# A change to a kernel

A Trainium2 kernel in raw Bass. Each change is traced through the code before it is run; then its result is given, and at the end why.

## The inputs

From the reference program:

~~~python
D_MODEL = 1024
BATCH = 1
SEQ = 512
DEPTH = 1
CHUNK = 64
MIX_W = D_MODEL
GLA_HEADS = 4
GLA_DV = MIX_W // 2 // GLA_HEADS
GLA_DK = GLA_DV // 2
GLA_QK_W = GLA_HEADS * GLA_DK
GLA_V_W = GLA_HEADS * GLA_DV
GLA_RANK = 16
GLA_GATE_NORM = 16.0
ATT_HEADS = 8
ATT_DH = (MIX_W - GLA_V_W) // ATT_HEADS
ATT_W = ATT_HEADS * ATT_DH
BAND_CHUNKS = 8
BAND = (BAND_CHUNKS + 1) * CHUNK
REL_CLIP = 128
PEER_HEADS = 8
N_KEYS = 128
N_EXPERTS = N_KEYS * N_KEYS
PEER_DK = 256
PEER_TOPK = 16
PEER_BLOCK = 128
PLE_DIM = 256
RMS_EPS = 1e-6
SPLIT_SIZES = (GLA_QK_W, GLA_QK_W, GLA_V_W, GLA_RANK, GLA_V_W, ATT_W, ATT_W, ATT_W)
SPLIT_POINTS = tuple(int(v) for v in np.cumsum(SPLIT_SIZES)[:-1])
IN_W = sum(SPLIT_SIZES)
kernel_name = 'hybrid_gla_bandattn_peer_ple'
_drawn_inputs = setup_inputs
def setup_inputs(seed: int = 0) -> dict:
    key = jax.random.key(seed)
    ks = jax.random.split(key, 20)
    nrm = jax.random.normal
    D = D_MODEL
    return {
        'x': nrm(ks[0], (BATCH, SEQ, D), jnp.float32),
        'p': nrm(ks[1], (DEPTH, BATCH, SEQ, PLE_DIM), jnp.float32),
        'norm_mix': 1.0 + 0.02 * nrm(ks[2], (DEPTH, D), jnp.float32),
        'w_in': nrm(ks[3], (DEPTH, D, IN_W), jnp.float32) * D ** -0.5,
        'gla_gate_w2': nrm(ks[4], (DEPTH, GLA_RANK, GLA_QK_W), jnp.float32) * GLA_RANK ** -0.5,
        'gla_gate_b': 0.1 * nrm(ks[5], (DEPTH, GLA_QK_W), jnp.float32),
        'gla_head_norm': 1.0 + 0.02 * nrm(ks[6], (DEPTH, GLA_DV), jnp.float32),
        'rel_bias': 0.1 * nrm(ks[7], (DEPTH, ATT_HEADS, 2 * REL_CLIP + 1), jnp.float32),
        'w_out': nrm(ks[8], (DEPTH, MIX_W, D), jnp.float32) * MIX_W ** -0.5,
        'norm_ffn': 1.0 + 0.02 * nrm(ks[9], (DEPTH, D), jnp.float32),
        'peer_wq': nrm(ks[10], (DEPTH, D, PEER_HEADS * PEER_DK), jnp.float32) * D ** -0.5,
        'peer_subkeys': nrm(ks[11], (DEPTH, PEER_HEADS, 2, N_KEYS, PEER_DK // 2), jnp.float32) * (PEER_DK // 2) ** -0.5,
        'peer_u': nrm(ks[12], (DEPTH, N_EXPERTS, D), jnp.float32) * D ** -0.5,
        'peer_v': nrm(ks[13], (DEPTH, N_EXPERTS, D), jnp.float32) * PEER_HEADS ** -0.5,
        'norm_ple': 1.0 + 0.02 * nrm(ks[14], (DEPTH, D), jnp.float32),
        'w_ple_gate': nrm(ks[15], (DEPTH, D, D), jnp.float32) * D ** -0.5,
        'w_ple': nrm(ks[16], (DEPTH, PLE_DIM, D), jnp.float32) * PLE_DIM ** -0.5,
        'final_norm': 1.0 + 0.02 * nrm(ks[17], (D,), jnp.float32),
    }
def setup_inputs(seed=0):
    import zlib
    import numpy as np
    out = dict(_drawn_inputs(seed))
    spreads = {}
    factors = {'gla_head_norm': 3.385,
     'rel_bias': 4.03,
     'norm_ple': 193.778,
     'final_norm': 23.755,
     'norm_ffn': 3.591}
    for name, (base, spread) in spreads.items():
        noise = np.random.default_rng([zlib.crc32(name.encode()), seed]).standard_normal(out[name].shape)
        drawn = base * np.exp(spread * noise) if base else spread * noise
        out[name] = __import__('jax').numpy.asarray(drawn.astype(out[name].dtype))
    for name, factor in factors.items():
        out[name] = (out[name] * factor).astype(out[name].dtype)
    return out
~~~

## The kernel

This version passes the check below. Parts that the changes do not touch are left out, as marked.

~~~python
import concourse.bass as bass
from concourse import mybir
from contextlib import ExitStack, contextmanager
F32 = mybir.dt.float32
F32R = mybir.dt.float32r
I32 = mybir.dt.int32
U32 = mybir.dt.uint32
ALU = mybir.AluOpType
ACT = mybir.ActivationFunctionType
AX = mybir.AxisListType
P = 128
SEQ, D = 512, 1024
NT, ND = SEQ // P, D // P
CHUNK = 64
NCH = SEQ // CHUNK
GLA_HEADS, GLA_DK, GLA_DV, RANK = 4, 64, 128, 16
# ... lines 17 to 24 left out
UQ, UK, UV, UG, UAQ, UAK, UAV = 0, 2, 4, 8, 12, 16, 20
# ... lines 26 to 32 left out
    def sem(self, name):
        self.names.append(name)
        again = self.names.count(name)
        self.used.append(self.nc.alloc_semaphore(name if again == 1 else f"{name}_{again}"))
        return self.used[-1]
    @contextmanager
    def stage(self):
        before, self.used = self.used, []
        with ExitStack() as mem:
            yield mem
        self.nc.clear_and_free_semaphores(self.used)
        self.nc.all_engine_barrier()
        self.used = before
    def keep(self, name, shape, dt):
        return self.ctx.enter_context(self.nc.sbuf_tensor(name, shape, dt))
class Chain:
    def __init__(self, eng, sem):
        self.eng, self.sem, self.n = eng, sem, 0
    def step(self, ins):
        self.n += 1
        ins.then_inc(self.sem, 1)
        return self.n
    def wait(self, n=None):
        self.eng.wait_ge(self.sem, self.n if n is None else n)
def three_pass(nc, out, ah, al, bh, bl, first, final, skip=False):
# ... lines 58 to 64 left out
        self.ssq, self.rms, self.rstd = [mem.enter_context(nc.sbuf_tensor(f"{n}_{tag}", [P, NT], F32))
                                         for n in ("ssq", "rms", "rstd")]
        self.s_ssq, self.s_rms, self.s_rstd, self.s_xn = [c.sem(f"{n}_{tag}") for n in ("ssq", "rms", "rstd", "xn")]
# ... lines 68 to 83 left out
        self.nc, self.c, self.src, self.banks = c.nc, c, src, banks
        self.s_tr, self.s_hi, self.s_lo = c.sem(f"flipped_{tag}"), c.sem(f"flip_high_{tag}"), c.sem(f"flip_low_{tag}")
# ... lines 86 to 106 left out
class RowWeights:
# ... lines 108 to 111 left out
        self.nc, self.stage = nc, stage
# ... lines 113 to 130 left out
    def product(self, pe, c, out, half, t, made):
        for d in range(ND):
# ... lines 133 to 136 left out
            tok = slice(t * P, (t + 1) * P)
# ... lines 138 to 140 left out
class Columns:
    def __init__(self, c, mem, tag, source):
        nc = c.nc
        self.nc, self.c, self.source = nc, c, source
        self.stage = [mem.enter_context(nc.sbuf_tensor(f"wst_{tag}{i}", [P, ND, P], F32)) for i in range(4)]
# ... lines 146 to 148 left out
        self.s_hi, self.s_lo, self.s_pe, self.s_out = [c.sem(f"{n}_{tag}") for n in ("whi", "wlo", "prod", "stored")]
# ... lines 150 to 167 left out
    def load(self, sp, n, r, fills, cols=P):
# ... lines 169 to 171 left out
    def high(self, act, n, r, fills, cols=P):
# ... lines 173 to 177 left out
    def low(self, pool, n, r, fills, cols=P):
# ... lines 179 to 181 left out
    def product(self, pe, ps, n, r, cols=P, part=(0, ND)):
# ... lines 183 to 191 left out
    def keep(self, dve, ps, n, r, dst):
        dve.wait_ge(self.s_pe, n + 1)
        self.nc.vector.tensor_scalar(dst, ps, 1.0, None, ALU.mult).then_inc(self.s_out, 1)
def start(c, cols, x, gain_src, rel_bias, table):
    nc = c.nc
    with c.stage() as mem:
        gain = mem.enter_context(nc.sbuf_tensor("gain_mix", [P, D], F32))
        XN = c.MIX
        bank = [mem.enter_context(nc.psum_tensor(f"sb{i}", [P, SEQ], F32)) for i in range(4)]
        norm, flip = Norm(c, mem, "mix", gain[:]), Flip(c, "mix", XN, bank)
# ... lines 202 to 205 left out
            def _(sp):
                for t in range(NT):
                    sp.dma_start(c.H[:, t, :], x[0, t * P:(t + 1) * P, :]).then_inc(s_x[t], 16)
                sp.dma_start(gain[:], gain_src).then_inc(s_g, 16)
                Columns.tiles(sp, lambda n, r, fills: cols.load(sp, n, r, fills), 0, 4)
                sp.dma_start(table[:], rel_bias.broadcast_to([P, ATT_HEADS, 2 * REL_CLIP + 1])).then_inc(s_t, 16)
                sp.wait_ge(s_t, 16)
            @block.gpsimd
            def _(pool):
                nc.gpsimd.memset(c.ident[:], 0.0).then_inc(s_id, 1)
                pool.wait_ge(s_id, 1)
                nc.gpsimd.affine_select(out=c.ident[:], in_=c.ident[:], compare_op=ALU.not_equal, fill=1.0, base=0,
                                        pattern=[[-1, P]], channel_multiplier=1).then_inc(s_id, 1)
                Columns.tiles(pool, lambda n, r, fills: cols.low(pool, n, r, fills), 0, 2)
            @block.tensor
            def _(pe):
                pe.wait_ge(s_id, 2)
                for t in range(NT):
                    pe.wait_ge(norm.s_xn, t + 1)
                    flip.transpose(pe, t)
# ... lines 226 to 251 left out
def attention_inputs(c, cols, table):
    nc = c.nc
    W = 3 * P
    rows = nc.dram_tensor("rev_tables", (P, ATT_HEADS, W), F32, kind="Internal").ap()
    with c.stage() as mem:
        rev = mem.enter_context(nc.sbuf_tensor("rev", [P, ATT_HEADS, W], F32))
        ps = [mem.enter_context(nc.psum_tensor(f"pa{i}", [P, SEQ], F32)) for i in range(2)]
        s_rev, s_out, s_in = c.sem("table_reversed"), c.sem("table_stored"), c.sem("bias_loaded")
        with nc.Block() as block:
            @block.sync
            def _(sp):
# ... lines 263 to 265 left out
                src = bass.AP(tensor=rows.tensor, offset=P - 1, ap=[[ATT_HEADS * W - 1, P], [W, ATT_HEADS], [1, 2 * P]])
# ... lines 267 to 270 left out
            def _(dve):
                nc.vector.tensor_copy(rev[:, :, P - 1:W - 1], table[:, :, 2 * REL_CLIP:0:-1]).then_inc(s_rev, 1)
                nc.vector.tensor_copy(rev[:, :, 0:P - 1], table[:, :, 2 * REL_CLIP:2 * REL_CLIP + 1]
                                      .broadcast_to([P, ATT_HEADS, P - 1])).then_inc(s_rev, 1)
                nc.vector.tensor_copy(rev[:, :, W - 1:W], table[:, :, 0:1]).then_inc(s_rev, 1)
                cols.tiles(dve, lambda n, r, fills: cols.keep(dve, ps[r % 2][:], n, r, c.PROJ[:, bass.ds(
                    in_unit(n) * SEQ, SEQ)]), 0, ATT_TILES)
            @block.scalar
            def _(act):
                cols.tiles(act, lambda n, r, fills: cols.high(act, n, r, fills), 2, ATT_TILES + 2)
            @block.gpsimd
            def _(pool):
                cols.tiles(pool, lambda n, r, fills: cols.low(pool, n, r, fills), 2, ATT_TILES + 2)
                pool.wait_ge(s_in, 16)
                nc.gpsimd.memset(c.BIAS[0:CHUNK, :, P + CHUNK:2 * P], NEG)
# ... lines 286 to 317 stand in the diff
    with c.stage() as mem:
        def sb(name, shape, dt=F32):
            return mem.enter_context(nc.sbuf_tensor(name, shape, dt))
        w2 = sb("gate_w2", [RANK, GLA_HEADS * GLA_DK])
        b = sb("gate_b", [P, NP])
        hn = sb("head_norm", [P, GLA_DV])
# ... lines 324 to 330 left out
        dm = sb("dm", [P, NP, SEQ])
        decay = sb("decay", [P, NP, NCH])
        KS = sb("KS", [P, NP, NT, P])
        AT = sb("AT", [P, GLA_HEADS, NT, P])
# ... lines 335 to 340 stand in the diff
        bank = [mem.enter_context(nc.psum_tensor(f"gb{i}", [P, SEQ], F32)) for i in range(8)]
        s_in, s_set = c.sem("gla_loaded"), c.sem("gla_consts")
        s_z, s_zmin, s_ln, s_d = c.sem("gla_z"), c.sem("gla_zmin"), c.sem("gla_ln"), c.sem("gla_diffs")
        s_e, s_a, s_v = c.sem("gla_exps"), c.sem("gla_act"), c.sem("gla_dve")
        s_qk, s_k4 = c.sem("gla_qk"), c.sem("gla_k4")
# ... lines 346 to 352 stand in the diff
            @block.sync
            def _(sp):
                sp.dma_start(w2[:], ins["gla_gate_w2"][0]).then_inc(s_in, 16)
                with nc.allow_non_contiguous_dma(reason="1 KiB of gate bias, once"):
                    sp.dma_start(b[:], ins["gla_gate_b"][0].rearrange("(m p) -> p m", p=P)).then_inc(s_in, 16)
                sp.dma_start(hn[:], ins["gla_head_norm"].broadcast_to([P, GLA_DV])).then_inc(s_in, 16)
            @block.gpsimd
            def _(pool):
# ... lines 361 to 363 left out
                nc.gpsimd.memset(AT[:], 0.0).then_inc(s_set, 1)
                for m in range(NP):
                    nc.gpsimd.memset(SS[:, m, 0, :], 0.0).then_inc(s_set, 1)
                pool.wait_ge(s_set, 4 + NP)
                nc.gpsimd.memset(chunks(starts[:])[:, :, 0:1], 0.0).then_inc(s_set, 1)
                nc.gpsimd.affine_select(out=maskf[:], in_=maskf[:], compare_op=ALU.is_ge, fill=0.0, base=0,
# ... lines 370 to 383 stand in the diff
                        last = nc.tensor.matmul(bank[h][:, t * P:(t + 1) * P], k1[r:r + GLA_DK, m, t * P:(t + 1) * P],
                                                q1[r:r + GLA_DK, m, t * P:(t + 1) * P], start=True, stop=True)
                    last.then_inc(s_at, 1)
                for m in range(NP):
# ... lines 388 to 392 left out
                pe.wait_ge(s_kss, NP)
# ... lines 394 to 404 left out
                for t in range(NT):
# ... lines 406 to 418 left out
                    last.then_inc(s_o, 1)
            @block.scalar
            def _(act):
                act.wait_ge(s_in, 48)
                ch = Chain(act, s_a)
                for m in range(NP):
                    act.wait_ge(s_z, m + 1)
                    ch.step(nc.scalar.activation(k1[:, m, :], bank[4 + m][:], ACT.Abs, bias=b[:, m:m + 1]))
                ch.wait()
                ch.step(nc.scalar.activation(k1[:], k1[:], ACT.Exp, scale=-1.0))
# ... lines 429 to 434 stand in the diff
                nc.scalar.activation(k1[:], dm[:], ACT.Exp, scale=-g).then_inc(s_e, 1)
                nc.scalar.activation(q2[:], cum[:], ACT.Exp, scale=g).then_inc(s_e, 1)
                act.wait_ge(s_d, 4)
                nc.scalar.activation(k4[:], k4[:], ACT.Exp, scale=g).then_inc(s_e, 1)
# ... lines 439 to 453 stand in the diff
                ch = Chain(dve, s_v)
                dve.wait_ge(s_in, 48)
                for m in range(NP):
                    dve.wait_ge(s_a, m + 1)
# ... lines 458 to 463 stand in the diff
                    ch.step(nc.vector.tensor_tensor(q1[:, m, :], q1[:, m, :], k1[:, m, :], ALU.subtract))
                ch.wait()
                for m in range(NP):
                    ch.step(nc.vector.tensor_tensor_scan(cum[:, m, :], starts[:], q1[:, m, :], 0.0, ALU.mult, ALU.add))
                ch.wait()
                for m in range(NP):
                    x = chunks(cum[:, m, :])
                    nc.vector.tensor_tensor(chunks(dm[:, m, :]), x, x[:, :, CHUNK // 2:CHUNK // 2 + 1]
                                            .broadcast_to([P, NCH, CHUNK]), ALU.subtract).then_inc(s_d, 1)
# ... lines 473 to 476 left out
                Q, K = [c.PROJ[:, u * SEQ:(u + NP) * SEQ].rearrange("p (m t) -> p m t", m=NP) for u in (UQ, UK)]
# ... lines 478 to 489 left out
                for h in range(GLA_HEADS):
# ... lines 491 to 493 left out
                    nc.vector.copy_predicated(AT[:, h, :, :], mask[:].unsqueeze(1).broadcast_to([P, NT, P]),
                                              bank[h][:].rearrange("p (t i) -> p t i", t=NT)).then_inc(s_ats, 1)
                for m in range(NP):
                    dve.wait_ge(s_ks, m + 1)
                    nc.vector.tensor_copy(KS[:, m, :, :], bank[6 + m][:].rearrange("p (t i) -> p t i", t=NT)).then_inc(s_kss, 1)
                dve.wait_ge(s_a, NP + 1 + NP)
                for n in range(NCH - 1):
                    for m in range(NP):
                        i = n * NP + m
                        dve.wait_ge(s_kv, i + 1)
                        if n:
                            dve.wait_ge(s_s, i - 1)
# ... lines 506 to 536 stand in the diff
    N = len(steps)
    scale = ATT_DH ** -0.5
    V0 = 2 * GLA_HEADS * GLA_DV
    with c.stage() as mem:
        def sb(name, shape, dt=F32):
            return mem.enter_context(nc.sbuf_tensor(name, shape, dt))
# ... lines 543 to 552 left out
        s_pv, s_o, s_ri = (c.sem("att_" + n) for n in ("pv", "out", "rinv"))
# ... lines 554 to 561 left out
        with nc.Block() as block:
            @block.tensor
            def _(pe):
# ... lines 565 to 573 left out
                def flip(i):
# ... lines 575 to 609 left out
            def _(dve):
# ... lines 611 to 626 left out
                def keep(i):
                    t, h = steps[i]
                    dve.wait_ge(s_pt, i + 1)
                    if i >= 2:
                        dve.wait_ge(s_pv, i - 1)
                    nc.vector.tensor_copy(pt[i % 2][:, 0:(t + 1) * P], ps_t[i % 2][:, 0:(t + 1) * P]).then_inc(s_pts, 1)
# ... lines 633 to 647 left out
                for i in range(N + 3):
# ... lines 649 to 652 left out
                    for n, half in work(i):
                        if half == 1:
                            rank = n == IN_TILES - 1
                            dst = c.GLR[:] if rank else c.PROJ[:, in_unit(n) * SEQ:(in_unit(n) + 1) * SEQ]
# ... lines 657 to 671 left out
            def _(pool):
                for n in range(ATT_TILES + 2, IN_TILES):
                    cols.low(pool, n, n % 4, n // 4 + 1, width(n))
            @block.sync
            def _(sp):
                for n in range(ATT_TILES + 4, IN_TILES):
                    cols.load(sp, n, n % 4, n // 4 + 1, width(n))
def mixer_output(c, w_out, gain_src, cols):
    nc = c.nc
    HALF = D // 2
    with c.stage() as mem:
        gain = mem.enter_context(nc.sbuf_tensor("gain_ffn", [P, D], F32))
        bank = [mem.enter_context(nc.psum_tensor(f"mb{i}", [P, SEQ], F32)) for i in range(8)]
        staging = [c.SC[:, j].rearrange("p u n -> p (u n)")[:, 0:D] for j in range(4)]
        mixed, flip, norm = Flip(c, "att", c.MIX, bank[0:4]), Flip(c, "ffn", c.MIX, bank[4:8]), \
            Norm(c, mem, "ffn", gain[:])
        w = RowWeights(c, mem, "out", w_out, staging)
        s_g, s_o, s_add = c.sem("gain_ffn_loaded"), c.sem("out_made"), c.sem("out_added")
        units = [(half, t) for half in range(2) for t in range(NT)]
# ... lines 691 to 694 left out
            def _(sp):
                for n in range(4):
                    w.load(sp, n)
                sp.dma_start(gain[:], gain_src).then_inc(s_g, 16)
                for n in range(4, w.N):
                    w.load(sp, n)
                cols.tiles(sp, lambda n, r, fills: cols.load(sp, n, r, fills), 0, 4)
# ... lines 702 to 732 left out
            def _(pool):
                for n in range(w.N):
                    w.low(pool, n)
                cols.tiles(pool, lambda n, r, fills: cols.low(pool, n, r, fills), 0, 2)
# ... lines 737 to 753 left out
    U, G = 2 * PH, PH // 2
    with c.stage() as mem:
        keys = mem.enter_context(nc.sbuf_tensor("keys", [P, U, P], F32))
        ps = [mem.enter_context(nc.psum_tensor(f"pq{i}", [P, SEQ], F32)) for i in range(2)]
        pk = [mem.enter_context(nc.psum_tensor(f"pk{i}", [P, SEQ], F32)) for i in range(G)]
        s_k, s_tr, s_kt = c.sem("keys_loaded"), c.sem("keys_flipped"), c.sem("keys_copied")
        with nc.Block() as block:
            @block.sync
            def _(sp):
                sp.dma_start(keys[:], subkeys.rearrange("h s n d -> n (h s) d")).then_inc(s_k, 16)
                cols.tiles(sp, lambda n, r, fills: cols.load(sp, n, r, fills), 4, U)
            @block.tensor
            def _(pe):
                cols.tiles(pe, lambda n, r, fills: cols.product(pe, ps, n, r), 0, U)
                pe.wait_ge(s_k, 16)
                for g in range(G):
                    for j in range(4):
                        last = nc.tensor.transpose(pk[g][:, j * P:(j + 1) * P], keys[:, 4 * g + j, :], c.ident[:])
                    last.then_inc(s_tr, 1)
            @block.scalar
            def _(act):
                cols.tiles(act, lambda n, r, fills: cols.high(act, n, r, fills), 2, U)
                for g in range(G):
                    act.wait_ge(s_tr, g + 1)
                    nc.scalar.activation(kt[:, g * SEQ:(g + 1) * SEQ], pk[g][:], ACT.Copy).then_inc(s_kt, 1)
            @block.gpsimd
            def _(pool):
                cols.tiles(pool, lambda n, r, fills: cols.low(pool, n, r, fills), 2, U)
            @block.vector
            def _(dve):
                cols.tiles(dve, lambda n, r, fills: cols.keep(dve, ps[r % 2][:], n, r,
                                                              c.Q[:, bass.ds(n * SEQ, SEQ)]), 0, U)
# ... lines 786 to 789 left out
        ps = [mem.enter_context(nc.psum_tensor(f"ks{i}", [P, SEQ], F32)) for i in range(8)]
# ... lines 791 to 803 left out
            def _(act):
                for u in range(0, U, 2):
                    act.wait_ge(s_sc, u + 1)
                    nc.scalar.activation(c.SC[:, :, u, :], ps[u % 8][:].rearrange("p (t n) -> p t n", t=NT),
                                         ACT.Copy).then_inc(s_st[0], 1)
            @block.vector
            def _(dve):
                for u in range(1, U, 2):
                    dve.wait_ge(s_sc, u + 1)
                    nc.vector.tensor_copy(c.SC[:, :, u, :],
                                          ps[u % 8][:].rearrange("p (t n) -> p t n", t=NT)).then_inc(s_st[1], 1)
class Ahead:
    def __init__(self, c, mem, u_tab, count):
        nc = c.nc
        def sb(name, shape, dt=F32):
            return [mem.enter_context(nc.sbuf_tensor(f"{name}{j}", shape, dt)) for j in range(2)]
        def sem(name):
            return c.ctx.enter_context(nc.semaphore(name))
        self.nc, self.c, self.u_tab, self.count = nc, c, u_tab, count
        self.ust, self.ut, self.gel = sb("au", [P, D]), sb("au_t", [P, ND, P]), sb("a_gelu", [P, SEQ])
        self.uh, self.ul = sb("au_hi", [P, ND, P], F32R), sb("au_lo", [P, ND, P], F32R)
        self.tr = [mem.enter_context(nc.psum_tensor(f"a_tr{k}", [P, 4, P], F32)) for k in range(2)]
        self.pa = [mem.enter_context(nc.psum_tensor(f"a_acts{j}", [P, SEQ], F32)) for j in range(2)]
        self.s_u, self.s_st = [sem("a_u_loaded0"), sem("a_u_loaded1")], [sem("a_put_aside0"), sem("a_put_aside1")]
        self.s_tr, self.s_hi, self.s_lo = sem("a_transposed"), sem("a_high"), sem("a_low")
        self.s_act, self.s_gelu = sem("a_acts"), sem("a_gelu")
    def load(self, sp, h, j, first=False):
# ... lines 831 to 833 left out
    def flip(self, pe, h, j, first=False):
# ... lines 835 to 842 left out
    def acts(self, pe, h, j, first=False):
# ... lines 844 to 850 left out
    def high(self, act, h, j, first=False):
# ... lines 852 to 858 left out
    def gelu(self, act, h, j, first=False):
# ... lines 860 to 867 left out
    def put_aside(self, sp, h, j):
        sp.wait_ge(self.s_gelu, h * 2 + (j + 1))
        sp.dma_start(self.c.aside[bass.ds(h * 2 + j, 1)].rearrange("a p t -> p (a t)"),
                     self.gel[j][:]).then_inc(self.s_st[j], 16)
    def sync_step(self, sp, h, final=False):
# ... lines 873 to 876 left out
    def tensor_step(self, pe, h, first=False, final=False):
# ... lines 878 to 882 left out
    def scalar_step(self, act, h, first=False, final=False):
        self.high(act, h, 1, first)
        self.gelu(act, h, 0, first)
        if not final:
            self.high(act, h + 1, 0)
        self.gelu(act, h, 1, first)
# ... lines 889 to 891 left out
def select_experts(c, ahead, steps):
    nc = c.nc
    U, NPAIR = 2 * PH, PH * TOPK
# ... lines 895 to 901 left out
    with c.stage() as mem:
        def sb(name, shape, dt=F32):
            return mem.enter_context(nc.sbuf_tensor(name, shape, dt))
# ... lines 905 to 923 left out
        ps = [mem.enter_context(nc.psum_tensor(f"se{i}", [P, SEQ], F32)) for i in range(3)]
        s_iota, s_v, s_d, s_ex = c.sem("iota_cand_set"), c.sem("select_dve"), c.sem("gate_diffs"), c.sem("gate_exps")
        s_tr = c.sem("pairs_tr")
        with nc.Block() as block:
            @block.gpsimd
            def _(pool):
                nc.gpsimd.iota(iota[:], [[1, NCAND]], base=0, channel_multiplier=0,
                               allow_small_or_imprecise_dtypes=True).then_inc(s_iota, 1)
                with pool.Fori(0, steps) as i:
                    ahead.pool_step(pool, i)
            @block.sync
            def _(sp):
                ahead.load(sp, 0, 0, True)
                ahead.load(sp, 0, 1, True)
                with sp.Fori(0, steps) as i:
                    ahead.sync_step(sp, i)
            @block.scalar
# ... lines 941 to 950 stand in the diff
                for t in range(NT):
                    for u in range(U):
                        ch.step(nc.vector.max(top[:, u, 0:8], c.SC[:, t, u, :]))
                    ch.wait()
# ... lines 955 to 958 left out
                    ch.wait(ch.n - U)
# ... lines 960 to 1023 left out
                ch.wait()
                ch.step(nc.vector.tensor_scalar(part[0][:], e_int[:], 7, None, ALU.arith_shift_right))
                ch.step(nc.vector.tensor_scalar(part[1][:], e_int[:], NKEYS - 1, None, ALU.bitwise_and))
                ch.wait()
                for i in range(2):
                    ch.step(nc.vector.tensor_copy(partf[i][:], part[i][:]))
                for i, dst in enumerate((c.I1T, c.I2T, c.GT)):
                    dve.wait_ge(s_tr, i + 1)
                    nc.vector.tensor_copy(dst[:], ps[i][:])
                c.select_steps = ch.n
            @block.tensor
# ... lines 1035 to 1047 stand in the diff
GT_BLK = 64
NB = SEQ // GT_BLK
def dense_gates(c, ahead, h0, v_tab):
    nc = c.nc
    RING, SLOTS, Q = 32, 16, 4
    TURN = 2 * GT_BLK
# ... lines 1054 to 1056 left out
    with c.stage() as mem:
# ... lines 1058 to 1062 left out
        ps = [mem.enter_context(nc.psum_tensor(f"dg{i}", [P, SEQ], F32)) for i in range(4)]
# ... lines 1064 to 1070 left out
        def steps(i, final):
# ... lines 1072 to 1074 left out
        with nc.Block() as block:
            @block.gpsimd
            def _(pool):
                nc.gpsimd.iota(iota[:], [[1, NKEYS]], base=0, channel_multiplier=0,
                               allow_small_or_imprecise_dtypes=True).then_inc(s_iota, 1)
                with pool.Fori(0, SEQ // RING + EXTRA_STEPS) as i:
                    ahead.pool_step(pool, i + h0)
            @block.vector
            def _(dve):
                dve.wait_ge(s_iota, 1)
                def hots(i, first):
                    for r in range(RING):
                        if r % Q == 0 and not (first and r < SLOTS):
                            dve.wait_ge(s_pe, i * NQ + (r // Q - (SLOTS // Q - 1)))
                        tok = bass.ds(i * RING + r, 1)
# ... lines 1090 to 1149 left out
            def _(sp):
                def piece(i, b, n):
                    sp.wait_ge(s_st, i * (TURN // Q) + (b + 1) * (GT_BLK // Q))
                    rows = slice(n * NKEYS // PIECES, (n + 1) * NKEYS // PIECES)
                    sp.dma_start(c.gates[bass.ds(i * 2 + b, 1), :, rows, :].rearrange("a p n t -> p (a n t)"),
                                 blk[b][:, rows, :].rearrange("p n t -> p (n t)")).then_inc(s_dma[b], 16)
                def turn(i, first, last):
                    for k, h in enumerate(steps(i, last)):
# ... lines 1158 to 1164 stand in the diff
                            elif k >= 4:
# ... lines 1166 to 1171 stand in the diff
                sp.wait_ge(s_v, 16 * len(c.vst))
                for b in range(2):
                    sp.wait_ge(s_dma[b], 16 * PIECES * T)
                    sp.wait_ge(ahead.s_st[b], 16 * (ahead.count // 2))
def experts(c, u_tab, v_tab, n0, n1, ready, later=()):
    nc = c.nc
    G, B = 2, 4
    HALF = D // 2
    tag = "_r" if ready else "_f"
# ... lines 1181 to 1187 stand in the diff
        vh = [sb(f"v_hi{j}", [P, D], F32R) for j in range(B)]
        vl = [sb(f"v_lo{j}", [P, D], F32R) for j in range(B)]
        gst = [sb(f"g{j}", [P, NB, G * GT_BLK]) for j in range(2)]
# ... lines 1191 to 1197 left out
        pa = [] if ready else [mem.enter_context(nc.psum_tensor(f"acts{j}", [P, SEQ], F32)) for j in range(2)]
        NPO = 8 if ready else 4
        po = [mem.enter_context(nc.psum_tensor(f"outs{j}{tag}", [P, HALF], F32)) for j in range(NPO)]
        s_u = [c.sem(f"u_loaded{j}") for j in range(B)]
        s_vl = [c.sem(f"v_loaded{j}") for j in range(B)]
        s_g = [c.sem(f"g_loaded{j}") for j in range(2)]
        s_tr, s_uhi, s_ulo, s_act = c.sem("u_transposed"), c.sem("u_high"), c.sem("u_low"), c.sem("acts_made")
        s_gelu, s_hid, s_hh, s_hl = c.sem("gelu_done"), c.sem("hid_made"), c.sem("hid_high"), c.sem("hid_low")
        s_vh, s_vlo, s_out, s_acc = c.sem("v_high"), c.sem("v_low"), c.sem("outs_made"), c.sem("outs_added")
        outs = [(t, h) for t in range(NT) for h in range(2)]
        NO = len(outs)
# ... lines 1209 to 1214 left out
        with nc.Block() as block:
            @block.sync
            def _(sp):
                def loads(i, first, last):
                    for j in range(B):
                        n = i * B + (n0 + j)
                        if ready:
                            if not first:
                                sp.wait_ge(s_hid, i * B + (j - 3))
                            sp.dma_start(gel[j][:], c.aside[bass.ds(n, 1)].rearrange("a p t -> p (a t)"))\
                                .then_inc(s_back[j], 16)
# ... lines 1226 to 1232 stand in the diff
                            sp.dma_start(gst[j // G][:], c.gates[:, :, bass.ds(n, G), :].rearrange(
                                "b p i t -> p b (i t)")).then_inc(s_g[j // G], 16)
                        if not first:
                            sp.wait_ge(s_vlo, i * B + (j - 3))
                        if not (first and ready):
                            sp.dma_start(vst[j][:], v_tab[bass.ds(n * P, P), :]).then_inc(s_vl[j], 16)
                turns(sp, loads)
                for dst, src in later:
                    sp.dma_start(dst, src).then_inc(s_later, 16)
                if later:
                    sp.wait_ge(s_later, 16 * len(later))
# ... lines 1244 to 1250 stand in the diff
                        for d in range(4):
                            last = nc.tensor.transpose(tr[k][:, d, :], ust[j % B][:, (4 * k + d) * P:(4 * k + d + 1) * P],
                                                       c.ident[:])
                    last.then_inc(s_tr, 1)
                def acts(i, j, first):
# ... lines 1256 to 1288 left out
            def _(act):
                def u_high(i, j, first):
                    act.wait_ge(s_tr, i * B + (j + 1))
                    if not (first and j < 2):
# ... lines 1293 to 1309 stand in the diff
                                act.wait_ge(s_hid, i * B + (j - 1))
                            nc.scalar.activation(gel[j % NG][:], pa[j % 2][:], ACT.Gelu).then_inc(s_gelu, 1)
                        act.wait_ge(s_hid, i * B + (j + 1))
                        nc.scalar.activation(hh[j][:], hid[j % 2][:], ACT.Copy).then_inc(s_hh, 1)
                turns(act, turn)
            @block.gpsimd
            def _(pool):
                def turn(i, first, last):
                    for j in range(B):
                        pool.wait_ge(s_vh, i * B + (j + 1))
                        nc.gpsimd.tensor_tensor(vl[j][:], vst[j][:], vh[j][:].bitcast(F32), ALU.subtract).then_inc(s_vlo, 1)
                turns(pool, turn)
            @block.vector
            def _(dve):
# ... lines 1324 to 1330 left out
                def add(i, g):
# ... lines 1332 to 1359 left out
def gated_embedding(c, w_gate, emb, w_emb, gain_ple, gain_final, out):
# ... lines 1361 to 1363 left out
    with c.stage() as mem:
        def sb(name, shape):
            return mem.enter_context(nc.sbuf_tensor(name, shape, F32))
        XN, value, et = sb("XN_tail", [P, NT, D]), sb("ple_value", [P, NT, D]), sb("emb_t", [P, KE, SEQ])
        gate = [sb(f"ple_gate{i}", [P, HALF]) for i in range(2)]
        bank = [mem.enter_context(nc.psum_tensor(f"tb{i}", [P, SEQ], F32)) for i in range(8)]
        norm, final = Norm(c, mem, "ple", gain_ple), Norm(c, mem, "final", gain_final)
        flip = Flip(c, "ple", XN, bank[0:4])
        w = RowWeights(c, mem, "gate", w_gate, c.vst)
        s_et, s_ett, s_val, s_vals = c.sem("emb_flipped"), c.sem("emb_copied"), c.sem("values_made"), c.sem("values_kept")
        s_z, s_sig, s_mul, s_add, s_o = c.sem("gates_z"), c.sem("gates_sig"), c.sem("gated"), c.sem("embedding_added"), \
            c.sem("out_stored")
        units = [(half, t) for half in range(2) for t in range(NT)]
        def z_bank(n):
            return bank[(n + 4) % 8]
        with nc.Block() as block:
            @block.sync
            def _(sp):
                for n in range(w.N):
                    w.load(sp, n)
                for t in range(NT):
                    sp.wait_ge(final.s_xn, t + 1)
                    sp.dma_start(out[0, t * P:(t + 1) * P, :], XN[:, t, :]).then_inc(s_o, 16)
                sp.wait_ge(s_o, 16 * NT)
# ... lines 1388 to 1446 left out
            def _(pool):
                for n in range(w.N):
                    w.low(pool, n)
            @block.vector
            def _(dve):
                def keep(n):
                    half, t = units[n]
                    dve.wait_ge(s_val, n + 1)
                    nc.vector.tensor_copy(value[:, t, half * HALF:(half + 1) * HALF], bank[4 + t][:]).then_inc(s_vals, 1)
# ... lines 1456 to 1476 left out
def build(nc, ins, out):
    with ExitStack() as ctx:
# ... lines 1479 to 1482 left out
        c.ident = c.keep("ident", [P, P], F32)
        c.eps = c.keep("eps", [P, 1], F32)
        c.MIX = c.keep("MIX", [P, NT, D], F32)
        c.vst = [c.MIX[:, j, :] for j in range(4)]
# ... lines 1487 to 1493 left out
        with ExitStack() as mem:
            def sb(name, shape):
                return mem.enter_context(nc.sbuf_tensor(name, shape, F32))
            c.PROJ, c.GLR, c.TOK = sb("PROJ", [P, NU_IN * SEQ]), sb("GLR", [RANK, SEQ]), sb("TOK", [P, NT, 1536])
            c.BIAS = sb("BIAS", [P, ATT_HEADS, 2 * P])
            with c.stage() as m2:
                cols = Columns(c, m2, "in", in_columns)
                with ExitStack() as m3:
                    table = m3.enter_context(nc.sbuf_tensor("rel_table", [P, ATT_HEADS, 2 * REL_CLIP + 1], F32))
# ... lines 1503 to 1509 stand in the diff
            w_q = ins["peer_wq"][0].rearrange("(k p) n -> p k n", p=P)
            with c.stage() as m2:
                cols = Columns(c, m2, "query", lambda n: w_q[:, :, bass.ds(n * P, P)])
                mixer_output(c, ins["w_out"][0], ins["norm_ffn"].broadcast_to([P, D]), cols)
                c.Q = m2.enter_context(nc.sbuf_tensor("queries", [P, 2 * PH * SEQ], F32))
# ... lines 1515 to 1520 left out
            c.gates = nc.dram_tensor("gates", (NB, NKEYS, NKEYS, GT_BLK), F32, kind="Internal").ap()
            c.aside = nc.dram_tensor("acts_aside", (N_AHEAD, P, SEQ), F32, kind="Internal").ap()
# ... lines 1523 to 1529 stand in the diff
            (emb[:], ins["p"][0, 0].rearrange("(t p) d -> p t d", p=P)),
            (w_emb[:], ins["w_ple"][0].rearrange("(k p) n -> p k n", p=P)),
            (gain_ple[:], ins["norm_ple"].broadcast_to([P, D])),
# ... lines 1533 to 1551 left out
~~~

## The check

Each version is built for the chip and then run in the instruction-level simulator with its race detector on. The run must end, and the outputs must be finite and agree with the reference within bounds. A version can fail by a data race, a semaphore race, a deadlock, NaN or inf, wrong values, a read of memory that it has not written, or a refusal by the build. The simulator fills memory that was never written with NaN and refuses most reads of bytes that still belong to an earlier tile.

## Change 1, to the kernel above

~~~diff
--- before.py
+++ after.py
@@ -286,32 +286,6 @@
             @block.tensor
             def _(pe):
                 cols.tiles(pe, lambda n, r, fills: cols.product(pe, ps, n, r), 0, ATT_TILES)
-def tokens_as_rows(c):
-    nc = c.nc
-    units = [UV + i for i in range(4)] + [UG + i for i in range(4)]
-    with c.stage() as mem:
-        ps = [mem.enter_context(nc.psum_tensor(f"tok{i}", [P, NT, P], F32)) for i in range(4)]
-        s_tr, s_act, s_dve = c.sem("tok_transposed"), c.sem("tok_stored_act"), c.sem("tok_stored_dve")
-        with nc.Block() as block:
-            @block.tensor
-            def _(pe):
-                for j, u in enumerate(units):
-                    if j >= 4:
-                        pe.wait_ge(s_dve if j % 2 else s_act, (j - 4) // 2 + 1)
-                    for t in range(NT):
-                        last = nc.tensor.transpose(ps[j % 4][:, t, :], c.PROJ[:, u * SEQ + t * P:u * SEQ + (t + 1) * P],
-                                                   c.ident[:])
-                    last.then_inc(s_tr, 1)
-            @block.scalar
-            def _(act):
-                for j in range(0, len(units), 2):
-                    act.wait_ge(s_tr, j + 1)
-                    nc.scalar.activation(c.TOK[:, :, j * P:(j + 1) * P], ps[j % 4][:], ACT.Copy).then_inc(s_act, 1)
-            @block.vector
-            def _(dve):
-                for j in range(1, len(units), 2):
-                    dve.wait_ge(s_tr, j + 1)
-                    nc.vector.tensor_copy(c.TOK[:, :, j * P:(j + 1) * P], ps[j % 4][:]).then_inc(s_dve, 1)
 def gla(c, ins):
     nc = c.nc
     NP = GLA_HEADS // 2
@@ -335,6 +309,7 @@
         SS = sb("states", [P, NP, NCH, 2 * GLA_DV])
         maskf = sb("maskf", [P, P])
         mask = sb("mask", [P, P], I32)
+        squares = sb("gla_squares", [P, GLA_DV])
         ssq = sb("gla_ssq", [P, NT * GLA_HEADS])
         rms = sb("gla_rms", [P, NT * GLA_HEADS])
         rstd = sb("gla_rstd", [P, NT * GLA_HEADS])
@@ -346,7 +321,15 @@
         s_ks, s_kss, s_at, s_ats = c.sem("gla_kst"), c.sem("gla_ks"), c.sem("gla_scores"), c.sem("gla_masked")
         s_kv, s_s, s_o, s_sq, s_sr, s_silu = c.sem("gla_kv"), c.sem("gla_state"), c.sem("gla_o"), c.sem("gla_sq"), \
             c.sem("gla_rms"), c.sem("gla_silu")
-        s_ss, s_m = c.sem("gla_ssq"), c.sem("gla_out")
+        s_gg, s_m = c.sem("gla_gates_scaled"), c.sem("gla_out")
+        s_tk, s_tka, s_tkd = c.sem("tok_flipped"), c.sem("tok_kept_act"), c.sem("tok_kept_dve")
+        tok_units = [UV + i for i in range(4)] + [UG + i for i in range(4)]
+        def tok_bank(j):
+            return bank[(0, 1, 2, 3, 6, 7, 0, 1)[j]]
+        def tok_dst(j):
+            return c.TOK[:, :, j * P:(j + 1) * P], tok_bank(j)[:].rearrange("p (t e) -> p t e", t=NT)
+        def o_head(t, h):
+            return bank[t + NT * (h % 2)][:, (h // 2) * GLA_DV:(h // 2 + 1) * GLA_DV]
         def chunks(x):
             return x.rearrange("p (n c) -> p n c", c=CHUNK)
         with nc.Block() as block:
@@ -370,14 +353,36 @@
                                         pattern=[[1, P]], channel_multiplier=-1).then_inc(s_set, 1)
                 pool.wait_ge(s_set, 6 + NP)
                 nc.gpsimd.memset(maskf[0:CHUNK, CHUNK:P], 0.0).then_inc(s_set, 1)
+                pool.wait_ge(s_in, 48)
+                pool.wait_ge(s_silu, 1)
+                W = GLA_HEADS * GLA_DV
+                for t in range(NT):
+                    g = c.TOK[:, t, W:2 * W].rearrange("p (h e) -> p h e", e=GLA_DV)
+                    nc.gpsimd.tensor_tensor(g, g, hn[:].unsqueeze(1).broadcast_to([P, GLA_HEADS, GLA_DV]),
+                                            ALU.mult).then_inc(s_gg, 1)
             ALL_SET = 7 + NP
             @block.tensor
             def _(pe):
+                def as_rows(j):
+                    if j == 6:
+                        pe.wait_ge(s_tka, 1)
+                    if j == 7:
+                        pe.wait_ge(s_tkd, 1)
+                    for t in range(NT):
+                        a = tok_units[j] * SEQ + t * P
+                        last = nc.tensor.transpose(tok_bank(j)[:, t * P:(t + 1) * P], c.PROJ[:, a:a + P], c.ident[:])
+                    last.then_inc(s_tk, 1)
+                for j in range(2):
+                    as_rows(j)
                 pe.wait_ge(s_in, 48)
                 for m in range(NP):
                     nc.tensor.matmul(bank[4 + m][:], w2[:, m * P:(m + 1) * P], c.GLR[:], start=True,
                                      stop=True).then_inc(s_z, 1)
+                for j in range(2, 8):
+                    as_rows(j)
                 pe.wait_ge(s_qk, 2 * NP)
+                pe.wait_ge(s_tka, 4)
+                pe.wait_ge(s_tkd, 4)
                 for h in range(GLA_HEADS):
                     m, r = h // 2, GLA_DK * (h % 2)
                     for t in range(NT):
@@ -429,6 +434,10 @@
                 ch.wait()
                 act.wait_ge(s_set, ALL_SET)
                 nc.scalar.activation(k1[:], k1[:], ACT.Ln, bias=one[:]).then_inc(s_ln, 1)
+                for j in range(0, 8, 2):
+                    act.wait_ge(s_tk, j + 1)
+                    dst, src = tok_dst(j)
+                    nc.scalar.activation(dst, src, ACT.Copy).then_inc(s_tka, 1)
                 act.wait_ge(s_d, 2)
                 g = 1.0 / GATE_NORM
                 nc.scalar.activation(q1[:], dm[:], ACT.Exp, scale=g).then_inc(s_e, 1)
@@ -439,15 +448,14 @@
                 for m in range(NP):
                     ch.step(nc.scalar.activation(decay[:, m, :], chunks(cum[:, m, :])[:, :, CHUNK - 1], ACT.Exp, scale=g))
                 gates = c.TOK[:, :, GLA_HEADS * GLA_DV:2 * GLA_HEADS * GLA_DV]
+                act.wait_ge(s_tkd, 4)
                 nc.scalar.activation(gates, gates, ACT.Silu).then_inc(s_silu, 1)
                 for t in range(NT):
                     act.wait_ge(s_o, t + 1)
-                    if t == 0:
-                        act.wait_ge(s_o, NT)
-                    for s in range(2):
-                        nc.scalar.activation(AT[:, t, s::2, :], bank[t + NT * s][:, 0:NP * GLA_DV].rearrange(
-                            "p (h e) -> p h e", e=P), ACT.Square).then_inc(s_sq, 1)
-                act.wait_ge(s_ss, NT)
+                    for h in range(GLA_HEADS):
+                        nc.scalar.activation(squares[:], o_head(t, h), ACT.Square,
+                                             accum_out=ssq[:, t * GLA_HEADS + h:t * GLA_HEADS + h + 1]).then_inc(s_sq, 1)
+                act.wait_ge(s_sq, NT * GLA_HEADS)
                 nc.scalar.activation(rms[:], ssq[:], ACT.Sqrt, scale=1.0 / GLA_DV, bias=c.eps[:]).then_inc(s_sr, 1)
             @block.vector
             def _(dve):
@@ -458,6 +466,10 @@
                     ch.step(nc.vector.tensor_scalar(q1[:, m, :], bank[4 + m][:], b[:, m:m + 1], 0.0, ALU.add, ALU.min))
                 dve.wait_ge(s_set, ALL_SET)
                 ch.step(nc.vector.tensor_copy(mask[:], maskf[:]))
+                for j in range(1, 8, 2):
+                    dve.wait_ge(s_tk, j + 1)
+                    dst, src = tok_dst(j)
+                    nc.vector.tensor_copy(dst, src).then_inc(s_tkd, 1)
                 dve.wait_ge(s_ln, 1)
                 ch.wait()
                 for m in range(NP):
@@ -506,31 +518,18 @@
                         nc.vector.scalar_tensor_tensor(
                             out=SS[:, m, n + 1, :], in0=SS[:, m, n, :], scalar=decay[:, m, n:n + 1],
                             in1=bank[4 + i % 4][:, 0:2 * GLA_DV], op0=ALU.mult, op1=ALU.add).then_inc(s_s, 1)
-                for t in range(NT):
-                    dve.wait_ge(s_sq, 2 * (t + 1))
-                    nc.vector.tensor_reduce(ssq[:, t * GLA_HEADS:(t + 1) * GLA_HEADS], AT[:, t, :, :], AX.X,
-                                            ALU.add).then_inc(s_ss, 1)
                 dve.wait_ge(s_sr, 1)
                 ch.step(nc.vector.reciprocal(rstd[:], rms[:]))
                 ch.wait()
-                dve.wait_ge(s_silu, 1)
+                dve.wait_ge(s_gg, NT)
                 W = GLA_HEADS * GLA_DV
                 for t in range(NT):
-                    o = c.MIX[:, t, 0:W].rearrange("p (h e) -> p h e", e=GLA_DV)
-                    for s in range(2):
-                        ch.step(nc.vector.tensor_tensor(
-                            o[:, s::2, :], bank[t + NT * s][:, 0:NP * GLA_DV].rearrange("p (h e) -> p h e", e=GLA_DV),
-                            rstd[:, t * GLA_HEADS + s:(t + 1) * GLA_HEADS:2].unsqueeze(2)
-                            .broadcast_to([P, NP, GLA_DV]), ALU.mult))
-                ch.wait()
-                for t in range(NT):
-                    o = c.MIX[:, t, 0:W].rearrange("p (h e) -> p h e", e=GLA_DV)
-                    ch.step(nc.vector.tensor_tensor(o, o, hn[:].unsqueeze(1).broadcast_to([P, GLA_HEADS, GLA_DV]),
-                                                    ALU.mult))
-                ch.wait()
-                for t in range(NT):
-                    nc.vector.tensor_tensor(c.MIX[:, t, 0:W], c.MIX[:, t, 0:W], c.TOK[:, t, W:2 * W],
-                                            ALU.mult).then_inc(s_m, 1)
+                    for h in range(GLA_HEADS):
+                        cols = slice(h * GLA_DV, (h + 1) * GLA_DV)
+                        nc.vector.scalar_tensor_tensor(
+                            out=c.MIX[:, t, cols], in0=o_head(t, h), scalar=rstd[:, t * GLA_HEADS + h:t * GLA_HEADS + h + 1],
+                            in1=c.TOK[:, t, W + h * GLA_DV:W + (h + 1) * GLA_DV], op0=ALU.mult,
+                            op1=ALU.mult).then_inc(s_m, 1)
 def band_attention(c, cols):
     nc = c.nc
     steps = [(t, h) for t in range(NT) for h in range(ATT_HEADS)]
@@ -941,10 +940,11 @@
             def _(act):
                 ahead.high(act, 0, 0, True)
                 ahead.scalar_step(act, 0, first=True)
-                with act.Fori(1, steps) as i:
+                with act.Fori(1, steps - 1) as i:
                     ahead.scalar_step(act, i)
                 act.wait_ge(s_d, NT)
                 nc.scalar.activation(ex[:], ex[:], ACT.Exp).then_inc(s_ex, 1)
+                ahead.scalar_step(act, steps - 1)
             @block.vector
             def _(dve):
                 ch = Chain(dve, s_v)
@@ -1035,13 +1035,17 @@
             def _(pe):
                 ahead.flip(pe, 0, 0, True)
                 ahead.tensor_step(pe, 0, first=True)
-                with pe.Fori(1, steps) as i:
+                with pe.Fori(1, steps - 1) as i:
                     ahead.tensor_step(pe, i)
+                ahead.flip(pe, steps - 1, 1)
+                ahead.acts(pe, steps - 1, 0)
+                ahead.flip(pe, steps, 0)
                 pe.wait_ge(s_v, c.select_steps)
                 for i, src in enumerate((partf[0], partf[1], gate)):
                     for t in range(NT):
                         last = nc.tensor.transpose(ps[i][:, t * P:(t + 1) * P], src[:, t, :], c.ident[:])
                     last.then_inc(s_tr, 1)
+                ahead.acts(pe, steps - 1, 1)
 SELECT_STEPS = 16
 EXTRA_STEPS = 2
 N_AHEAD = 2 * (SELECT_STEPS + SEQ // 32 + EXTRA_STEPS)
@@ -1158,7 +1162,8 @@
                         for j in range(2):
                             if not (last and h == FINAL):
                                 ahead.load(sp, h + 1, j)
-                            ahead.put_aside(sp, h, j)
+                            if k < TURN // RING:
+                                ahead.put_aside(sp, h, j)
                             n = 2 * (k % 2) + j
                             if k in (2, 3):
                                 piece(i, 0, n)
@@ -1166,6 +1171,8 @@
                                 piece(i, 1, n)
                             elif not first:
                                 piece(i - 1, 1, n)
+                            if k >= TURN // RING:
+                                ahead.put_aside(sp, h, j)
                 for j in range(len(c.vst)):
                     sp.dma_start(c.vst[j][:], v_tab[j * P:(j + 1) * P, :]).then_inc(s_v, 16)
                 turns(sp, turn)
@@ -1181,7 +1188,7 @@
     with c.stage() as mem:
         def sb(name, shape, dt=F32):
             return mem.enter_context(nc.sbuf_tensor(name + tag, shape, dt))
-        ust = [] if ready else [sb(f"u{j}", [P, D]) for j in range(B)]
+        ust = c.ust
         vst = c.vst
         uh = [sb(f"u_hi{j}", [P, ND, P], F32R) for j in range(0 if ready else 2)]
         ul = [sb(f"u_lo{j}", [P, ND, P], F32R) for j in range(0 if ready else 2)]
@@ -1226,7 +1233,7 @@
                         else:
                             if not first:
                                 sp.wait_ge(s_tr, i * B + (j - 3))
-                            sp.dma_start(ust[j][:], u_tab[bass.ds(n * P, P), :]).then_inc(s_u[j], 16)
+                                sp.dma_start(ust[j][:], u_tab[bass.ds(n * P, P), :]).then_inc(s_u[j], 16)
                         if j % G == 0:
                             if not first:
                                 sp.wait_ge(s_hid, i * B + (j - 2))
@@ -1244,7 +1251,8 @@
             @block.tensor
             def _(pe):
                 def flip(i, j, first):
-                    pe.wait_ge(s_u[j % B], 16 * i + (16 if j < B else 32))
+                    if not (first and j < B):
+                        pe.wait_ge(s_u[j % B], 16 * i + (0 if j < B else 16))
                     if not (first and j == 0):
                         pe.wait_ge(s_ulo, i * B + j)
                     for k in range(2):
@@ -1293,17 +1301,24 @@
                         act.wait_ge(s_act, i * B + (j - 1))
                     for k in range(2):
                         nc.scalar.activation(uh[j % 2][:, 4 * k:4 * k + 4, :], tr[k][:], ACT.Copy).then_inc(s_uhi, 1)
+                def v_high(i, j, first):
+                    if not (first and ready):
+                        act.wait_ge(s_vl[j], 16 * i + (0 if ready else 16))
+                    if not first:
+                        act.wait_ge(s_out, i * (2 * NO) + (j // G - 1) * NO)
+                    nc.scalar.activation(vh[j][:], vst[j][:], ACT.Copy).then_inc(s_vh, 1)
                 def turn(i, first, last):
                     if first and not ready:
                         u_high(0, 0, True)
+                    if first and ready:
+                        v_high(0, 0, True)
                     for j in range(B):
                         if not (last and j == B - 1) and not ready:
                             u_high(i, j + 1, first)
                         if not (first and ready):
-                            act.wait_ge(s_vl[j], 16 * i + (0 if ready else 16))
-                        if not first:
-                            act.wait_ge(s_out, i * (2 * NO) + (j // G - 1) * NO)
-                        nc.scalar.activation(vh[j][:], vst[j][:], ACT.Copy).then_inc(s_vh, 1)
+                            v_high(i, j, first)
+                        elif j + 1 < B:
+                            v_high(i, j + 1, first)
                         if not ready:
                             act.wait_ge(s_act, i * B + (j + 1))
                             if not (first and j < 2):
@@ -1503,7 +1518,6 @@
                     start(c, cols, ins["x"], ins["norm_mix"].broadcast_to([P, D]), ins["rel_bias"], table)
                     attention_inputs(c, cols, table)
                 band_attention(c, cols)
-            tokens_as_rows(c)
             gla(c, ins)
         with ExitStack() as mem:
             c.SC = mem.enter_context(nc.sbuf_tensor("scores", [P, NT, 2 * PH, NKEYS], F32))
@@ -1523,7 +1537,10 @@
             ahead = Ahead(c, mem, ins["peer_u"][0], N_AHEAD)
             select_experts(c, ahead, SELECT_STEPS)
             dense_gates(c, ahead, SELECT_STEPS, ins["peer_v"][0])
-        experts(c, ins["peer_u"][0], ins["peer_v"][0], 0, N_AHEAD, True)
+        u_tab = ins["peer_u"][0]
+        c.ust = [c.keep(f"u{j}", [P, D], F32) for j in range(4)]
+        experts(c, u_tab, ins["peer_v"][0], 0, N_AHEAD, True,
+                [(c.ust[j][:], u_tab[(N_AHEAD + j) * P:(N_AHEAD + j + 1) * P, :]) for j in range(4)])
         emb, w_emb = c.keep("emb", [P, NT, PLE], F32), c.keep("w_emb", [P, PLE // P, D], F32)
         gain_ple, gain_final = c.keep("gain_ple", [P, D], F32), c.keep("gain_final", [P, D], F32)
         experts(c, ins["peer_u"][0], ins["peer_v"][0], N_AHEAD, NKEYS, False, [
~~~

### Trace

1. The diff in order:
 - `tokens_as_rows` and its call go.
 - `gla` gains `squares`, `s_gg`, `s_tk`, `s_tka`, `s_tkd`, `tok_bank` and `o_head`.
 - Pool scales the gates by `hn`; PE flips eight units through banks 0,1,2,3,6,7,0,1.
 - ACT and DVE evacuate even and odd units; ACT squares per head with `accum_out`.
 - DVE ends with a fused `scalar_tensor_tensor`.
 - `select_experts` peels step `steps - 1` on ACT and PE.
 - `dense_gates` moves `put_aside` after `piece` for k >= 4.
 - `experts` takes `c.ust`, preloaded by the ready call's `later`, and shifts the `s_u` counts.
 - `v_high` becomes a function, one tile ahead in the first ready turn.

2. Flips on PE. Units 0 and 1 go to banks 0 and 1, the gate matmuls to 4 and 5, units 2 to 5 to banks 2, 3, 6, 7. Unit 6 returns to bank 0 after `pe.wait_ge(s_tka, 1)`, which is ACT's copy of unit 0. Unit 7 returns to bank 1 after `s_tkd` 1, DVE's copy of unit 1. Is a bank shared while read? ACT reads banks 0, 2, 6, 0 and DVE 1, 3, 7, 1, so they never meet. Scores to banks 0..3 follow `s_tka` 4 and `s_tkd` 4, which also free 6 and 7 for `KS`. The bank rule of the Trainium skill's PSUM page is met here.

3. Deadlock in that prologue? ACT's tok copies stand after Ln, which needs `s_z`, `s_in` and `s_set`. PE sends `s_z` after units 0 and 1 with no wait on ACT. Pool's new `s_silu` wait follows all seven plus NP `s_set` increments. DVE's odd copies need `s_tk` 2, 4, 6, 8; `s_tk` 8 needs only `s_in` 48, `s_tka` 1 and `s_tkd` 1. No cycle.

4. Who makes the gate columns that Silu reads? Units 4..7 land in `TOK[:, :, 512:1024]`: 4 and 6 by ACT, 5 and 7 by DVE. Silu is preceded by `act.wait_ge(s_tkd, 4)`, which covers 5 and 7. Units 4 and 6 increment `s_tka` to 3 and 4, and only PE waits for `s_tka`. The old code needed no wait, since `tokens_as_rows` closed with a barrier.

5. Can another ACT wait imply those two copies? After them ACT runs `act.wait_ge(s_d, 2)`, Exp to `q1`, `k1` and `q2`, `act.wait_ge(s_d, 4)`, Exp on `k4`, the decay Exps, then the `s_tkd` wait. `s_d` 1 and 2 come from DVE after `s_ln`, and Ln is before the copies. `s_tkd` 4 rests on `s_tk` 8, behind `s_tka` 1 only. `s_d` 3 and 4 come from lines left out; the printed lines show no dependence there on `s_e` or `s_tka`. No `ch.wait()` stands in this span. So the read of units 4 and 6 has only queue order behind it.

6. Does queue order suffice? The Trainium skill's VectorE page says that the DRAIN emitted after every DVE op does not make a same-engine read after write safe, and gives a ScalarE accumulator output read stale as an example. It also says an intervening operation removed the measured stale read, so silicon would probably give the right values with seven activations between. The check asks for an ordering, though. The kernel itself waits on its own engine at distance: Abs to Exp has `ch.wait()`, and the selection has `ch.wait(ch.n - U)`, 16 instructions back. By that discipline the Silu read is unordered against two writes.

7. The `squares` scratch. Sixteen activations write the same `squares[:]`, each incrementing `s_sq`, with no own wait between them; only `s_o` waits appear. This is write after write on one engine with no semaphore. In the passing kernel the Pool waits `s_set, 6 + NP` before overwriting part of `maskf`. The values are never read, so a race report is the only consequence. `ssq` itself is read after `act.wait_ge(s_sq, 16)`, which closes it.

8. Does ACT read the outputs too early? The old wait for `s_o, NT` guarded `AT`, which squares overwrote while PE still read it. Now `AT` is untouched, and heads of row t sit in banks t and t + 4 while PE works on t + 1. That closes.

9. Final product: `rstd` is awaited by `ch.wait()`, the gates by `s_gg` NT, and `s_sr` implies all ACT bank reads are over. There is one PSUM input and one SBUF input, so it is legal. Pool touches only SBUF and waits on `s_in` 48 for `hn`.

10. `select_experts`: PE's peeled step runs flip(15,1), acts(15,0), flip(16,0), the pair transposes, then acts(15,1). ACT waits `s_d` NT, which DVE supplies without the ahead work, makes `s_ex`, then runs step 15. PE waits for `s_v` after flip(16,0), whose ACT partners follow `s_ex`; DVE gets there without PE's peeled step. No cycle appears in the printed lines.

11. `dense_gates`: `TURN // RING` is 128 / 32 = 4, so only the two extra steps reorder. `piece(i, 1, n)` waits on the second block; whether ACT could be stuck in a gelu before it turns on lines left out.

12. `experts`: the non-ready turn 0 loads no `ust`; turn 1 brings `s_u` to 16. Flip waits 16·i for j < 4: turn 1 waits 16, a middle turn 7 waits 112, the last turn 14 waits 224. For j = 4 in turn 0 it waits 16. The rows `(N_AHEAD + j) * P` with N_AHEAD = 68 match n = 68 + j. `sp.wait_ge(s_later, 64)` and the stage barrier complete them. Closes.

13. `v_high` in the ready first turn: tile 0 before the loop, then j + 1 for j = 0..2, each tile once; `vst` was loaded before. `s_vh` still climbs in tile order.

14. Weighing: synchronisation between engines closes in the printed lines. What stays open is ACT against itself: the Silu read of columns it copied without waiting on `s_tka` 4, then the repeated `squares` writes. Both stand on every schedule if same-engine accesses need a semaphore, and the first is met earlier. The forecast is a data race, with a pass possible if the detector takes ACT's in-order queue as an order.

Verdict before the run: it fails with a data race (chance of passing: 40 in 100).

### Result

The version failed with a data race.

~~~text
RaceCondition: Single-core race (core 0)
READ(TOK) without proper synchronization with prior op WRITE(TOK) which is Activation instruction #77, but this READ is only synchronized with Activation instructions through #75.
Prior Instruction I-2093 : ACT Activation wait:S[tok_flipped]>=5 out=[dt.float32@TOK_set+512:[[6144, 128], [1536, 4], [1, 128]]] in=[dt.float32@gb6_set:[[512, 128], [1, 512]], 0, 1, 0] func=ActivationFunctionType.Copy  update:S[tok_kept_act]++1
Current Instruction I-2105 : ACT Activation wait:S[tok_kept_dve]>=4 out=[dt.float32@TOK_set+512:[[6144, 128], [1536, 4], [1, 512]]] in=[dt.float32@TOK_set+512:[[6144, 128], [1536, 4], [1, 512]], 0, 1, 0] func=ActivationFunctionType.Silu  update:S[gla_silu]++1
~~~

## Trying a fix

Step 4 found this fault: Silu I-2105 waits only for tok_kept_dve >= 4, while I-2093 is the copy of unit 4, waiting for tok_flipped >= 5 and incrementing tok_kept_act. Silu needs tok_kept_act 4. Step 7's repeated squares writes share the missing own-engine wait and are mended too.

~~~diff
--- before.py
+++ after.py
@@ -450,8 +450,11 @@
                 gates = c.TOK[:, :, GLA_HEADS * GLA_DV:2 * GLA_HEADS * GLA_DV]
                 act.wait_ge(s_tkd, 4)
+                act.wait_ge(s_tka, 4)
                 nc.scalar.activation(gates, gates, ACT.Silu).then_inc(s_silu, 1)
                 for t in range(NT):
                     act.wait_ge(s_o, t + 1)
                     for h in range(GLA_HEADS):
+                        if t or h:
+                            act.wait_ge(s_sq, t * GLA_HEADS + h)
                         nc.scalar.activation(squares[:], o_head(t, h), ACT.Square,
                                              accum_out=ssq[:, t * GLA_HEADS + h:t * GLA_HEADS + h + 1]).then_inc(s_sq, 1)
~~~

All four `s_tka` increments come from copies issued before the new wait, so it can be met and orders both ACT-written gate columns before Silu. Before each later square, `t * GLA_HEADS + h` equals the squares already issued, so every scratch write is ordered after the previous one and no increment is skipped. No memory is added. The remaining risk is a second fault in the parts that had not run, such as the peeled selection step or the preloaded `c.ust`. Chance of passing: 80 in 100.

The patched version passed the check.

The pass confirms that the added `act.wait_ge(s_tka, 4)` cures the reported race and that nothing else in the patched version fails the check; the patched version was not run on a chip. The waits on `s_sq` order each square after the previous one, which the reported race did not ask for. No run tested the squares without them, so their need is not proven. Nothing of the change is undone.

## Why change 1 failed

The rule, from the message, is that ACT's queue order does not count as completion: a read needs a wait or an explicit drain that covers its own engine's writes too. Before the change, `tokens_as_rows` closed its stage with `nc.all_engine_barrier()`, which protected Silu's read. The Trainium skill's VectorE page reports stale same-engine reads, removed by one intervening DVE op. Several activations intervene here, so harm on a chip is unclear.

The trace in hindsight. Step 4 decided it, and the message's "through #75" settles step 5's doubt about the left-out `s_d` lines. Step 14's doubt whether the checker accepts queue order for this read is settled: it does not. Step 6 says "seven activations between"; the code gives Exp to `q1`, `k1`, `q2`, `k4` and NP = 2 decay Exps, six after unit 6's copy, and seven only after unit 4's, counting unit 6's copy. Step 7's `squares` writes come after the read that stopped the first run, and the patched version orders them, so whether they race unordered was not tested. Step 11 rested on left-out lines; the patched version's pass shows no deadlock there.

To carry over. When a stage that ended in a barrier is merged into another, list each consumer's producers, its own engine included, and check that a wait covers each producer's last write, either directly or through what another engine waited for before it signalled. Here `s_tkd` 4 covered unit 0's copy through `s_tka` 1, but not the copies of units 4 and 6.
